# A change to a kernel

A Trainium2 kernel in raw Bass. Each change is traced through the code before it is run; then its result is given, and at the end why.

## The inputs

From the reference program:

~~~python
D_MODEL = 2048
BATCH = 1
SEQ = 256
DEPTH = 1
CHUNK = 64
PLE_DIM = 256
ATT_HEAD_DIM = 64
ATT_HEADS = D_MODEL // ATT_HEAD_DIM
ATT_KV_HEADS = ATT_HEADS // 8
WINDOW = 128
WIN_CHUNKS = WINDOW // CHUNK
ROPE_THETA = 10000.0
ATT_WIDTH = ATT_HEADS * ATT_HEAD_DIM
ATT_KV_WIDTH = ATT_KV_HEADS * ATT_HEAD_DIM
DN_KEY_DIM = 128
DN_VAL_DIM = 128
DN_HEADS = D_MODEL // DN_VAL_DIM
DN_QK_WIDTH = DN_HEADS * DN_KEY_DIM
DN_V_WIDTH = DN_HEADS * DN_VAL_DIM
DN_CONV_CH = 2 * DN_QK_WIDTH + DN_V_WIDTH
CONV_WIDTH = 4
D_FF = ((8 * D_MODEL + 3 * 256 - 1) // (3 * 256)) * 256
IN_SPLITS = (ATT_WIDTH, ATT_KV_WIDTH, ATT_KV_WIDTH, DN_QK_WIDTH, DN_QK_WIDTH, DN_V_WIDTH,
             DN_V_WIDTH, DN_HEADS, DN_HEADS, D_MODEL, D_MODEL)
IN_IS_VALUE = (False, False, True, False, False, True, False, False, False, False, False)
IN_WIDTH = sum(IN_SPLITS)
LN_EPS = 1e-5
RMS_EPS = 1e-6
L2_EPS = 1e-6
DEEPNORM_ALPHA = (2.0 * DEPTH) ** 0.25
~~~

The reference program's inputs, by name, type and shape:

~~~text
x: float32 [1, 256, 2048]
p: float32 [1, 1, 256, 256]
w_in: float32 [1, 2048, 14880]
b_in: float32 [1, 14880]
att_sinks: float32 [1, 32]
dn_conv_w: float32 [1, 4, 6144]
dn_a_log: float32 [1, 16]
dn_dt_bias: float32 [1, 16]
dn_norm_g: float32 [1, 128]
w_br_att: float32 [1, 2048, 2048]
w_br_dn: float32 [1, 2048, 2048]
w_out: float32 [1, 2048, 2048]
ln_mix_g: float32 [1, 2048]
ln_mix_b: float32 [1, 2048]
w_ffn_gate: float32 [1, 2048, 5632]
w_ffn_up: float32 [1, 2048, 5632]
w_ffn_down: float32 [1, 5632, 2048]
w_ple_gate: float32 [1, 2048, 2048]
b_ple_gate: float32 [1, 2048]
w_ple_proj: float32 [1, 256, 2048]
ln_ffn_g: float32 [1, 2048]
ln_ffn_b: float32 [1, 2048]
~~~

## The kernel

This version passes the check below. Parts that the changes do not touch are left out, as marked.

~~~python
from contextlib import ExitStack
import numpy as np
import concourse.bass as bass
from concourse import mybir
F32 = mybir.dt.float32
F32R = mybir.dt.float32r
I32 = mybir.dt.int32
ALU = mybir.AluOpType
ACT = mybir.ActivationFunctionType
AX = mybir.AxisListType
ds = bass.ds
P = 128
T = 256
TT = T // P
# ... lines 15 to 18 left out
HEADS = 16
PAIRS = HEADS // 2
# ... lines 21 to 25 left out
LN_EPS, RMS_EPS, L2_EPS = 1e-5, 1e-6, 1e-6
# ... lines 27 to 29 left out
LAST_AT = {1 + c * 54 // 30: c for c in range(31)}
# ... lines 31 to 53 left out
C_IDENT, C_CAUSAL = 0, 128
# ... lines 55 to 62 left out
C_KEEP = C_ONE + 8
C_CUM, C_ONES = C_KEEP, C_KEEP + 128
C_END = C_KEEP + 256
ONCE = {
    "scalar_setup": ("wdb_hi", "ealog", "bcol", "p_hi", "eneg", "yabs", "eabs", "eg", "kdecs"),
    "vector_setup": ("wdb_lo", "k_rot", "dbda_cols", "taps_in", "p_lo", "halves", "sinks_in", "dbda_rows", "dt_sum",
                     "graw", "gcol_in", "gsums_out", "pad_zero", "nbeg"),
    "tensor_setup": ("set_cols", "dbda", "dbda_t", "gsums", "k_cols"),
# ... lines 71 to 82 stand in the diff
def constants():
# ... lines 84 to 87 left out
    c[:, C_CAUSAL:C_CAUSAL + P] = np.where(i <= j, 0.0, -BIG)
# ... lines 89 to 117 left out
def build(nc, A, out):
    ctx = ExitStack()
    with ctx:
        at = [nc.sbuf_base + (-nc.sbuf_base) % 32]
        def place(name, shape, dtype=F32, where=None):
            size = 4
            for n in shape[1:]:
                size *= n
            size += -size % 32
            top = at if where is None else where
            if size >= 1024:
                top[0] += -top[0] % 512
            off = top[0]
            top[0] += size
            assert off + size <= nc.sbuf_usable_end, (name, off, size)
            return nc.alloc_sbuf_tensor_at(name, shape, dtype, offset=off)
# ... lines 134 to 148 left out
        cst = place("cst", [P, C_KEEP])
# ... lines 150 to 152 left out
        beta = place("beta", [P, TT, HEADS])
# ... lines 154 to 159 stand in the diff
        pl = place("pl", [P, 2, T], F32R)
        at[0] += -at[0] % 512
        ws_at = at[0]
        cq = place("cq", [P, 2, T])
        ck = place("ck", [P, 2, T])
# ... lines 165 to 167 left out
        G = place("G", [P, 4, P])
        Em = place("Em", [P, 4, P])
        AT = place("AT", [P, 4, P])
        Tm = place("Tm", [P, 4, P])
        Um = place("Um", [P, 4, P])
        tmp = place("tmp", [P, 4, P])
        QKT = place("QKT", [P, 4, P])
        bv = place("bv", [P, 4, P])
        kd = place("kd", [P, 2, P])
# ... lines 177 to 182 left out
        VU = place("VU", [P, 3, 4, 32])
# ... lines 184 to 190 left out
        pTE = place("pTE", [P, 512], where=o)
        pTO = place("pTO", [P, 512], where=o)
# ... lines 193 to 246 left out
        dense = ctx.enter_context(nc.psum_tensor("dense", [P, 4, 512], F32))
        C = ctx.enter_context(nc.psum_tensor("chain", [P, 4, 512], F32))
        sems = {}
        def sem(name):
            name = ONCE_OF[name][0] if name in ONCE_OF else name
            if name not in sems:
                sems[name] = ctx.enter_context(nc.semaphore(name))
            return sems[name]
        one = cst[:, C_ONE:C_ONE + 1]
        last_mask = cst[:, C_LAST:C_LAST + 64]
        def quadrant(q):
            return slice(32 * q, 32 * q + 32)
# ... lines 259 to 262 left out
        def four(m):
            return m.unsqueeze(1).to_broadcast([P, 4, P])
        def per_pair(m, p):
            return m[:, :, ds(2 * p, 2)].rearrange("p t h -> p h t")
        def by_head(m):
            return m.rearrange("p (h t) -> p h t", h=2)
        def each(m, n):
            return m.unsqueeze(2).to_broadcast([P, n, P])
        def flat(m):
            return m.rearrange("p a b -> p (a b)")
# ... lines 273 to 297 left out
        def _(sp):
# ... lines 299 to 373 left out
                sp.dma_start(out[0][t * P:(t + 1) * P, c], res[:, t, c]).then_inc(sem("stored"), 16)
# ... lines 375 to 380 stand in the diff
            b_in = A["b_in"][0]
# ... lines 382 to 399 left out
            def decay_in(p):
                for h in range(2):
                    pool.dma_start(G[:, 2 * h:2 * h + 2, :].rearrange("p t c -> p (t c)"),
                                   grow[2 * p + h:2 * p + h + 1].rearrange("o t c -> o (t c)").unsqueeze(1).to_broadcast(
                                       [1, P, T])).then_inc(sem("G_in"), 16)
            pool.wait_ge(sem("pad_zero"), due("pad_zero"))
            pool.memset(VU[:, 1], 0.0)
# ... lines 407 to 409 left out
            pool.memset(Um[:], 0.0).then_inc(sem("y_zero"), 1)
            def unit_blocks(p):
# ... lines 412 to 424 stand in the diff
                    pool.wait_ge(sem("qrot"), PAIRS + 1)
                    pool.wait_ge(sem("kvS"), PAIRS + 1)
                else:
                    pool.wait_ge(sem("gate_sum"), n - 1)
                pool.dma_start(gbias2[:, n % 2, :], b_in[GA + 512 * n:GA + 512 * n + 512].partition_broadcast(P)).then_inc(
# ... lines 430 to 435 stand in the diff
                gate_bias(n)
# ... lines 437 to 444 left out
        def _(pe):
# ... lines 446 to 479 left out
            def x_to_cols(b):
# ... lines 481 to 484 left out
                for k in range(2):
                    for t in range(TT):
                        tr = pe.transpose(C[:, b % 4, (2 * k + t) * P:(2 * k + t) * P + P],
                                          xrow[:, t, (2 * b + k) * P:(2 * b + k) * P + P], ident[:])
                tr.then_inc(sem("x_cols"), 1)
            pe.wait_ge(sem("kS_zero"), 1)
# ... lines 491 to 511 left out
            for k in range(2):
                for t in range(TT):
                    tr = pe.transpose(C[:, 3, (2 * k + t) * P:(2 * k + t) * P + P], prow[:, t, k * P:k * P + P], ident[:])
# ... lines 515 to 552 left out
            for g in range(KV):
                for t in range(TT):
# ... lines 555 to 575 stand in the diff
                tr.then_inc(sem("k_rows"), 1)
            def v_to_rows(p):
                pe.wait_ge(sem("silv"), p + 1)
                for h in range(2):
                    for t in range(TT):
                        tr = pe.transpose(C[:, 3, (2 * h + t) * P:(2 * h + t) * P + P], cv[:, h, t * P:t * P + P], ident[:])
                tr.then_inc(sem("v_rows"), 1)
            def q_to_rows(p):
                pe.wait_ge(sem("QKm"), p + 1)
                for x in range(4):
                    tr = pe.transpose(C[:, 1, x * P:x * P + P], cq[:, x // 2, (x % 2) * P:(x % 2) * P + P], ident[:])
                tr.then_inc(sem("q_rows"), 1)
            def inv_level(p, n):
# ... lines 589 to 594 stand in the diff
                for x in range(4):
                    if n < 5:
                        mm = pe.matmul(vu[:, :, x, :], Ym[:, x, :], VU[:, :, x, :], start=True, stop=True)
                    else:
                        mm = pe.matmul(vu[:, 0, x, :], Yz[:, 0, x, :], VU[:, 2, x, :], start=True, stop=True)
                mm.then_inc(sem("x_prod"), 1)
            def inv_last_y(p):
                pe.wait_ge(sem("t_rows"), p + 1)
                for x in range(4):
                    mm = pe.matmul(C[:, 2, x * CH:x * CH + CH], AT[:, x, :], Tm[:, x, 0:CH], start=True, stop=True)
                mm.then_inc(sem("y_prod"), 1)
            def inv_last_x(p):
                pe.wait_ge(sem("y_out"), nth("y_out", 6, p))
                pe.wait_ge(sem("u_other"), p + 1)
                pe.wait_ge(sem("q_eps"), p + 1)
                for x in range(4):
                    mm = pe.matmul(C[:, 1, x * CH:x * CH + CH], Yz[:, 1, x, :], Um[:, x, CH:P], start=True, stop=True)
                mm.then_inc(sem("xt_prod"), 1)
# ... lines 613 to 630 left out
                mm.then_inc(sem("o_prod"), 1)
# ... lines 632 to 639 left out
                pe.wait_ge(sem("qdec"), p + 1)
# ... lines 641 to 644 left out
                mm.then_inc(sem("o_prod"), 1)
            def o_to_cols(p):
                pe.wait_ge(sem("o_scaled"), p + 1)
                for x in range(4):
                    tr = pe.transpose(C[:, 1, x * P:x * P + P], tmp[:, x, :], ident[:])
                tr.then_inc(sem("o_cols"), 1)
            def att_q(i, chain):
# ... lines 652 to 654 left out
                for u in range(4):
                    tr = pe.transpose(C[:, 3, u * P:u * P + P], qr[:].rearrange("p h d -> p (h d)")[:, u * P:u * P + P], ident[:])
                tr.then_inc(sem("q_cols"), 1)
# ... lines 658 to 667 left out
                mm.then_inc(sem("scores"), 1)
# ... lines 669 to 681 stand in the diff
                        mm = pe.matmul(C[64 * b:64 * b + 64, 3, n * T:n * T + T], vS[:, n, :], m[:, b * T:b * T + T],
                                       start=True, stop=True)
# ... lines 684 to 702 stand in the diff
                    scan_s(p, att)
                elif k == 20:
                    scan_ks(p)
                elif k == 22:
# ... lines 707 to 712 stand in the diff
                elif k in (6, 8):
# ... lines 714 to 720 left out
            def mixer_turn(i, chain):
                pos = Pos(4 * U_LOOP, 32, i)
                for k in range(32):
                    s = k // 8
                    if k % 8 == 0:
                        if s == 0 and chain:
                            pe.wait_ge(sem("joined"), 4 * i - 1)
                        elif s == 1:
                            pe.wait_ge(sem("joined"), 4 * i) if chain else pe.wait_ge(sem("rows_out"), 5)
                        elif s == 2:
                            pe.wait_ge(sem("joined"), 4 * i + 1)
# ... lines 732 to 739 stand in the diff
                mixer_turn(i, True)
            for n in range(64):
                c = n // 16
                if n == 0:
                    pe.wait_ge(sem("joined"), 4 * PAIRS - 1)
                elif n == 16:
                    pe.wait_ge(sem("joined"), 4 * PAIRS)
                elif n % 16 == 0:
                    pe.wait_ge(sem("gate_sum"), c - 1)
# ... lines 749 to 754 stand in the diff
                    if c == 0 and k % 2 == 0:
# ... lines 756 to 761 left out
            def merged_to_cols(c):
                pe.wait_ge(sem("prod"), c + 5)
                for b in range(2 * c, 2 * c + 2):
                    if b >= 4:
                        pe.wait_ge(sem("m_lo"), b - 3)
                    for k in range(2):
                        for t in range(TT):
                            tr = pe.transpose(C[:, b % 4, (2 * k + t) * P:(2 * k + t) * P + P],
# ... lines 770 to 798 left out
            def h1_to_cols(b):
# ... lines 800 to 803 left out
                for k in range(2):
                    for t in range(TT):
                        tr = pe.transpose(dense[:, b % 2, (2 * k + t) * P:(2 * k + t) * P + P],
# ... lines 807 to 859 left out
        def _(act):
# ... lines 861 to 910 left out
            act.activation(kdecs[:], st[:, 6], ACT.Exp).then_inc(sem("kdecs"), 1)
            act.wait_ge(sem("k_cols"), due("k_cols"))
            act.wait_ge(sem("k_zero"), 1)
            for g in range(KV):
                c0 = (g % 2) * T
                act.activation(kTall[:, 2 * g, 64:192], C[:, 1 + g // 2, c0:c0 + 128],
                               ACT.Copy).then_inc(sem("kT_out"), 1)
                act.activation(kTall[:, 2 * g + 1, :], C[:, 1 + g // 2, c0 + 64:c0 + 256],
                               ACT.Copy).then_inc(sem("kT_out"), 1)
            def pad_in(i, s):
                for f in range(2):
                    if f == 0:
# ... lines 923 to 925 left out
                        elif not isinstance(i, int):
# ... lines 927 to 929 left out
                    r = act.activation(pad[:, f, 3:T + 3], dense[:, 2 * ((s + 1) % 2) + f, 0:T], ACT.Identity,
# ... lines 931 to 948 stand in the diff
                    for f in range(2):
                        r = act.activation(zb[:, f, :], dense[:, f, 0:T], ACT.Identity,
                                           bias=bcol[:, ds(48 + f + 2 * p, 1)])
                    r.then_inc(sem("evicted"), 1)
# ... lines 953 to 980 stand in the diff
                    act.wait_ge(sem("q_rows"), p + 1)
                    act.wait_ge(sem("k_sum"), p + 1)
                    for x in range(4):
                        r = act.activation(tmp[:, x, :], C[:, 1, x * P:x * P + P], ACT.Square, accum_out=row[:, 10, x:x + 1])
                    r.then_inc(sem("q_sum"), 1)
                    act.wait_ge(sem("q_sum"), p + 1)
                    act.activation(row[:, 7, :], row[:, 10, :], ACT.Identity, bias=epsc[:, 2:3],
                                   scale=RMS_EPS * P).then_inc(sem("q_eps"), 1)
                elif k == 6:
                    act.wait_ge(sem("joined"), 4 * p + 4)
                    act.activation(flat(tmp[:]), flat(zb[:]), ACT.Tanh, scale=0.5).then_inc(sem("tanh"), 1)
                elif k in (18, 21):
                    c = (k - 18) // 3
                    act.wait_ge(sem("w_prod"), nth("w_prod", c, p))
                    for h in range(2):
                        x = 2 * h + c
                        r = act.activation(w[:, c, h, :], C[:, 2, h * P:h * P + P], ACT.Copy, scale=row[:, 2, x:x + 1])
                    r.then_inc(sem("w_out"), 1)
                elif k in (20, 22):
# ... lines 1000 to 1005 stand in the diff
                                           accum_out=row[:, 6, x:x + 1])
                    if c == 1:
                        r.then_inc(sem("o_sum"), 1)
            def inverse_k(k, p):
                if k in (5, 7, 9, 11, 13):
                    n = (k - 5) // 2
# ... lines 1012 to 1017 stand in the diff
                        r = act.activation(Um[quadrant(q), :, quadrant(q + 1)],
                                           C[quadrant(q), 0, 0:P].rearrange("p (x c) -> p x c", x=4), ACT.Copy)
                    r.then_inc(sem("u_other"), 1)
            def att_k(k, i):
                if k == 5:
                    act.wait_ge(sem("q_cols"), i + 1)
                    act.activation(qT[:].rearrange("p n u c -> p u n c"),
                                   C[:, 3, :].rearrange("p (u n c) -> p u n c", u=4, n=2),
                                   ACT.Copy).then_inc(sem("qTc"), 1)
                elif k == 10:
                    act.wait_ge(sem("scores"), 2 * i + 2)
                    act.activation(flat(sO[:]), C[:, 3, :], ACT.Copy).then_inc(sem("sO"), 1)
                elif k in (11, 12):
# ... lines 1031 to 1033 left out
                    for r in range(4):
                        q = 4 * n + r
                        a = act.activation(m[:, r, :], m[:, r, :], ACT.Exp, bias=sm[:, 2, q:q + 1], scale=ATT_SCALE,
                                           accum_out=sm[:, 4, q:q + 1])
                    if n == 0:
                        act.activation(sm[:, 5, :], sm[:, 3, :], ACT.Exp).then_inc(sem("exps"), 1)
# ... lines 1040 to 1050 stand in the diff
                                   C[:, 3, :].rearrange("p (n u c) -> p u n c", n=2, u=4),
                                   ACT.Copy).then_inc(sem("att_out"), 1)
            def mixer_turn(i, chain):
                pos = Pos(4 * U_LOOP + LEAD, 32, i)
                for k in range(32):
# ... lines 1056 to 1071 stand in the diff
                act.wait_ge(sem("gate_sum"), n + 1)
                act.activation(gate_rows(n), gate_rows(n), ACT.Tanh, scale=0.5).then_inc(sem("gate"), 1)
            def merged_hi(b):
                act.wait_ge(sem("m_cols"), b + 1)
                act.activation(xh[:, 2 * b:2 * b + 2, :], two(C[:, b % 4, :]), ACT.Copy,
                               scale=0.5).then_inc(sem("m_hi"), 1)
            for n in range(64):
# ... lines 1079 to 1085 stand in the diff
                        act.wait_ge(sem("on"), 8)
                    m = bh[:, 2 * b:2 * b + 2, :]
                    act.activation(m.rearrange("p u (t c) -> p u t c", t=TT), att_cols(b),
                                   ACT.Copy).then_inc(sem("b_hi"), 1)
# ... lines 1090 to 1136 left out
            for n in range(72):
# ... lines 1138 to 1142 left out
                if n in (20, 36, 52, 71):
                    g = (20, 36, 52, 71).index(n)
                    act.wait_ge(sem("pgate"), g + 1)
                    act.activation(flat(pg[:, g % 2]), flat(pg[:, g % 2]), ACT.Tanh,
                                   scale=0.5).then_inc(sem("ptanh"), 1)
# ... lines 1148 to 1169 left out
        def _(dve):
# ... lines 1171 to 1315 left out
            def conv(i, k):
# ... lines 1317 to 1320 left out
                dst = (cq, ck, cv)[s][:, f, :]
                if n % 8 == 0:
                    dve.wait_ge(sem("evicted"), 4 * i + s + 1)
                    b0 = 2 * ((s + 1) % 2)
                    dve.tensor_tensor(pad[:, :, 3:T + 3], pad[:, :, 3:T + 3], dense[:, b0:b0 + 2, T:2 * T],
                                      ALU.add).then_inc(sem("joined"), 1)
# ... lines 1327 to 1332 left out
                if j == 0:
                    dve.tensor_scalar(dst, src, tap, None, ALU.mult).then_inc(sem(name), 1)
# ... lines 1335 to 1368 stand in the diff
                dve.tensor_tensor(Ym[:].rearrange("p x (q c) -> p x q c", q=4),
                                  Vt[:].unsqueeze(2).to_broadcast([P, 4, 4, 32]), level_mask(n),
                                  ALU.mult).then_inc(sem("y_out"), 1)
            def inverse_k(k, p):
                if k in (5, 7, 9, 11):
                    n = (k - 5) // 2
                    dve.wait_ge(sem("vu_out"), nth("vu_out", n, p))
                    level_matrix(p, n + 1, flat(VU[:, 0]))
                elif k == 13:
                    dve.wait_ge(sem("vu_out"), nth("vu_out", 4, p))
                    for q in range(0, 4, 2):
                        a = dve.transpose(Yz[quadrant(q + 1), 0, :, quadrant(q)], flat(VU[quadrant(q), 1]))
                    a.then_inc(sem("y_out"), 1)
                elif k == 14:
                    for q in range(2):
                        dve.transpose(Tm[quadrant(q), :, quadrant(q)], flat(VU[quadrant(q), 2]))
                elif k == 15:
                    dve.wait_ge(sem("x_prod"), nth("x_prod", 5, p))
                    dve.transpose(Tm[quadrant(1), :, quadrant(0)], C[quadrant(0), 0, 0:P]).then_inc(sem("t_rows"), 1)
            def chain_k(k, p):
                if k == 0:
                    dve.wait_ge(sem("tanh"), nth("tanh", 2, p))
                    dve.scalar_tensor_tensor(flat(cv[:]), flat(QKT[:]), 1.0, flat(cv[:]), ALU.add,
                                             ALU.mult).then_inc(sem("silv"), 1)
                elif k == 1:
                    dve.wait_ge(sem("E"), p + 1)
# ... lines 1395 to 1417 stand in the diff
                                             ALU.mult).then_inc(sem("silz"), 1)
                elif k == 4:
                    dve.wait_ge(sem("evicted"), 4 * p + 4)
                    dve.tensor_tensor(zb[:], zb[:], dense[:, 0:2, T:2 * T], ALU.add).then_inc(sem("joined"), 1)
                    inverse_root("length", row[:, 1, :], row[:, 4, :], p)
                    dve.tensor_tensor(row[:, 5, :], row[:, 4, :], row[:, 1, :], ALU.mult).then_inc(sem("k_len"), 1)
                elif k == FIRST:
                    dve.wait_ge(sem("packed"), p + 1)
# ... lines 1426 to 1428 left out
                    level_matrix(p, 0, flat(VU[:, 0]))
                elif k == 6:
                    dve.wait_ge(sem("k_len"), p + 1)
                    dve.wait_ge(sem("v_copied"), p + 1)
                    dve.tensor_tensor(bv[:], bv[:], each(row[:, 5, :], 4), ALU.mult).then_inc(sem("bv"), 1)
                    dve.wait_ge(sem("egb"), p + 1)
                    dve.tensor_tensor(qd[:], cq[:, :, P:T], qd[:], ALU.mult).then_inc(sem("qdec"), 1)
                elif k == 7:
                    dve.wait_ge(sem("qdec"), p + 1)
                elif k == 16:
                    dve.wait_ge(sem("y_prod"), p + 1)
                    dve.tensor_tensor(Yz[:, 1, :, 0:CH], C[:, 2, 0:T].rearrange("p (x s) -> p x s", x=4),
                                      four_of(last_mask), ALU.mult).then_inc(sem("y_out"), 1)
                elif k == 17:
                    dve.wait_ge(sem("xt_prod"), p + 1)
                    dve.tensor_scalar(Um[0:CH, :, CH:P], C[0:CH, 1, 0:T].rearrange("p (x s) -> p x s", x=4), 1.0, None,
                                      ALU.mult).then_inc(sem("u_last"), 1)
                elif k == 19:
                    dve.wait_ge(sem("s_prod"), p + 1)
                    dve.tensor_scalar(flat(S[:]), C[:, 0, 0:T], 1.0, None, ALU.mult).then_inc(sem("state"), 1)
# ... lines 1449 to 1458 left out
                    dve.tensor_tensor(row[:, 8, :], row[:, 6, :], row[:, 7, :], ALU.add).then_inc(sem("o_eps"), 1)
                elif k == 23:
                    dve.wait_ge(sem("o_eps"), p + 1)
# ... lines 1462 to 1467 left out
                                             ALU.mult, ALU.mult).then_inc(sem("on"), 1)
            def att_k(k, i):
# ... lines 1470 to 1487 left out
                elif k in (12, 13):
# ... lines 1489 to 1491 left out
                    dve.tensor_tensor(sm[:, 6, c], sm[:, 4, c], sm[:, 5, c], ALU.add).then_inc(sem("row_sum"), 1)
                    dve.wait_ge(sem("row_sum"), 2 * i + n + 1)
                    dve.reciprocal(sm[:, 7, c], sm[:, 6, c]).then_inc(sem("row_inv"), 1)
                    dve.wait_ge(sem("row_inv"), 2 * i + n + 1)
                    m = (sE, sO)[n]
                    dve.tensor_tensor(m[:], m[:], sm[:, 7, c].unsqueeze(2).to_broadcast([P, 4, P]),
# ... lines 1498 to 1504 stand in the diff
                ts = flat(sO[:]).rearrange("p (h c) -> p h c", c=32)
                cos = cst[:, ds(C_COS + 32 * t, 32)].unsqueeze(1).to_broadcast([P, 16, 32])
                sin = cst[:, ds(C_SIN + 32 * t, 32)].unsqueeze(1).to_broadcast([P, 16, 32])
# ... lines 1508 to 1513 left out
                dve.tensor_tensor(qr[:, :, 32:64], tc[:, :, 1], ts[:, :, 0], ALU.add).then_inc(sem("qrot"), 1)
            def keys_values(i, j):
                if i >= 0 if isinstance(i, int) else True:
                    dve.wait_ge(sem("pv"), i + 1)
                for b in range(2):
                    R = slice(64 * b, 64 * b + 64)
                    dve.tensor_scalar(kS[R, b, :], kTall[R, ds(j, 1), :].rearrange("p o n -> p (o n)"), 1.0, None,
                                      ALU.mult)
                dve.tensor_scalar(vS[:], vall[:, ds(j, 1), :, :].rearrange("p o n d -> p (o n) d"), 1.0, None,
                                  ALU.mult).then_inc(sem("kvS"), 1)
            def mixer_turn(i, chain):
                pos = Pos(4 * U_LOOP + LEAD, 32, i)
# ... lines 1526 to 1531 stand in the diff
                        rotate(i, (i + 1) % PAIRS)
                    elif k == 21:
                        keys_values(i, (i + 1) % PAIRS)
                    qk_front(k, i)
                    conv(i, k)
# ... lines 1537 to 1543 stand in the diff
            rotate(-1, 0)
            keys_values(-1, 0)
            mixer_turn(0, False)
            with dve.Fori(1, PAIRS) as i:
# ... lines 1548 to 1552 left out
            def gate_sum(n):
                y = group_of(n, 4 * (U_GA if n < 4 else U_GB))
                dve.wait_ge(sem(f"bias_in{n % 2}"), 16 * (n // 2 + 1))
                if n == 0:
                    dve.wait_ge(sem("att_out"), PAIRS)
# ... lines 1558 to 1562 left out
            def att_gated(c):
# ... lines 1564 to 1566 left out
                dve.scalar_tensor_tensor(g, g, 1.0, y, ALU.add, ALU.mult).then_inc(sem("prod"), 1)
            def dn_gated(c):
# ... lines 1569 to 1571 left out
                dve.scalar_tensor_tensor(g, g, 1.0, y, ALU.add, ALU.mult).then_inc(sem("branch_d"), 1)
                dve.wait_ge(sem("branch_d"), c + 1)
                dve.wait_ge(sem("prod"), c + 1)
                dve.tensor_tensor(gate_rows(c), gate_rows(c), g, ALU.add).then_inc(sem("prod"), 1)
# ... lines 1576 to 1579 left out
                                         ALU.subtract).then_inc(sem("m_lo"), 1)
# ... lines 1581 to 1588 stand in the diff
                    dve.tensor_tensor(bl[:, 2 * b:2 * b + 2, :].rearrange("p u (t c) -> p u t c", t=TT), att_cols(b),
# ... lines 1590 to 1775 left out
~~~

## The check

Each version is built for the chip and then run in the instruction-level simulator with its race detector on. The run must end, and the outputs must be finite and agree with the reference within bounds. A version can fail by a data race, a semaphore race, a deadlock, NaN or inf, wrong values, a read of memory that it has not written, or a refusal by the build. The simulator fills memory that was never written with NaN and refuses most reads of bytes that still belong to an earlier tile.

## Change 1, to the kernel above

~~~diff
--- before.py
+++ after.py
@@ -71,12 +71,16 @@
 }
 ONCE_OF = {name: (kind, n + 1) for kind, names in ONCE.items() for n, name in enumerate(names)}
 FIRST = 32
+STAGE = {0: 0, 1: 1, 2: 2, 3: 3, 6: 4, 7: 5, 8: 6, 10: 8, 20: 18, 21: 19, 22: 20, 23: 21, 24: 22, 25: 23, 28: 26, 29: 27}
+LEVEL = {0: FIRST, 2: 5, 4: 7, 6: 9, 8: 11, 11: 13, 12: 14, 13: 15, 15: 16, 16: 17}
 def stage_at(k):
-    return k if k < 4 else k - 3 if k >= 19 else k - 2 if 6 <= k < 18 else FIRST if k == 5 else None
+    return STAGE.get(k)
+def level_at(k):
+    return LEVEL.get(k)
 def due(name, v=1):
     return ONCE_OF[name][1] if name in ONCE_OF else v
 SERIES = {"tanh": (0, 4), "y_out": (0, 7), "x_prod": (0, 6), "vu_out": (0, 5), "w_prod": (0, 2), "w_out": (0, 2),
-          "o_prod": (0, 2), "length": (0, 11), "rms": (0, 11)}
+          "o_prod": (0, 2), "length": (0, 3), "rms": (0, 3)}
 def nth(name, n, p):
     first, count = SERIES[name]
     return count * p + n - first + 1
@@ -154,6 +158,7 @@
         kdecs = place("kdecs", [P, TT, HEADS])
         gneg = place("gneg", [P, TT, HEADS])
         row = place("row", [P, 16, 4])
+        power = place("power", [P, 4])
         ghalf = place("ghalf", [P, 1])
         sinks = place("sinks", [P, PAIRS, 8])
         ph = place("ph", [P, 2, T], F32R)
@@ -375,6 +380,7 @@
             sp.wait_ge(sem("stored"), 16 * 2 * TT)
         @block.gpsimd
         def _(pool):
+            pool.memset(power[:], -0.5)
             pool.memset(kS[:], 0.0).then_inc(sem("kS_zero"), 1)
             pool.memset(kTall[:].rearrange("p (g t) n -> p g t n", t=TT)[:, :, 0, 0:64], 0.0).then_inc(sem("k_zero"), 1)
             pool.memset(vall[:].rearrange("p (g t) n d -> p g t n d", t=TT)[0:64, :, 0, 0, :], 0.0).then_inc(sem("v_zero"), 1)
@@ -412,13 +418,28 @@
                 if p:
                     pool.wait_ge(sem("u_last"), p)
                 pool.tensor_copy(VU[:, 2], four_of(cst[:, C_UNIT:C_UNIT + 32])).then_inc(sem("seed"), 1)
+            def power_of(name, ready, x, y, p):
+                pool.wait_ge(sem(ready), p + 1)
+                pool.tensor_tensor(y, x, power[:], ALU.pow).then_inc(sem(f"{name}_power"), 1)
+            def causal(p):
+                pool.wait_ge(sem("G_in"), 32 * p + 32)
+                if p:
+                    pool.wait_ge(sem("ATc"), p)
+                    pool.wait_ge(sem("QKm"), p)
+                pool.tensor_tensor(Em[:], G[:], four(cst[:, C_CAUSAL:C_CAUSAL + P]), ALU.add).then_inc(sem("am"), 1)
+            pool.wait_ge(sem("kS_zero"), 1)
             decay_in(0)
+            unit_blocks(0)
+            causal(0)
             for p in range(PAIRS):
-                unit_blocks(p)
+                power_of("length", "k_eps", row[:, 1, :], row[:, 4, :], p)
                 if p + 1 < PAIRS:
+                    pool.wait_ge(sem("egb"), p + 1)
                     pool.wait_ge(sem("am"), p + 1)
-                    pool.wait_ge(sem("egb"), p + 1)
                     decay_in(p + 1)
+                    causal(p + 1)
+                    unit_blocks(p + 1)
+                    power_of("rms", "o_eps", row[:, 8, :], row[:, 9, :], p)
             def gate_bias(n):
                 if n < 2:
                     pool.wait_ge(sem("att_out"), PAIRS)
@@ -430,6 +451,8 @@
                     sem(f"bias_in{n % 2}"), 16)
             for n in range(6):
                 gate_bias(n)
+                if n == 3:
+                    power_of("rms", "o_eps", row[:, 8, :], row[:, 9, :], PAIRS - 1)
             pool.wait_ge(sem("b_lo"), 8)
             pool.dma_start(res[:], A["x"][0].rearrange("(t p) n -> p t n", p=P)).then_inc(sem("res_in"), 16)
             for n in range(6, 8):
@@ -555,21 +578,20 @@
                     tr = pe.transpose(C[:, 1 + g // 2, (2 * (g % 2) + t) * P:(2 * (g % 2) + t) * P + P],
                                       krot[:, t, g].rearrange("p a d -> p (a d)"), ident[:])
             tr.then_inc(sem("k_cols"), 1)
-            def kk_qk(p):
-                pe.wait_ge(sem("silk"), p + 1)
-                if not isinstance(p, int) or p:
-                    pe.wait_ge(sem("on"), p)
+            def kk(p):
                 for x in range(4):
                     c = slice((x % 2) * P, (x % 2) * P + P)
                     mm = pe.matmul(C[:, 0, x * P:x * P + P], ck[:, x // 2, c], ck[:, x // 2, c], start=True, stop=True)
                 mm.then_inc(sem("KK"), 1)
+            def qk(p):
                 pe.wait_ge(sem("silq"), p + 1)
-                pe.wait_ge(sem("am"), p + 1)
+                pe.wait_ge(sem("ATc"), p + 1)
                 for x in range(4):
                     c = slice((x % 2) * P, (x % 2) * P + P)
                     mm = pe.matmul(C[:, 1, x * P:x * P + P], ck[:, x // 2, c], cq[:, x // 2, c], start=True, stop=True)
                 mm.then_inc(sem("QKp"), 1)
             def k_to_rows(p):
+                pe.wait_ge(sem("silk"), p + 1)
                 for h in range(2):
                     for t in range(TT):
                         tr = pe.transpose(C[:, 2, (2 * h + t) * P:(2 * h + t) * P + P], ck[:, h, t * P:t * P + P], ident[:])
@@ -589,6 +611,7 @@
                 pe.wait_ge(sem("y_out"), nth("y_out", n, p))
                 if n == 0:
                     pe.wait_ge(sem("seed"), p + 1)
+                    pe.wait_ge(sem("beside"), p + 1)
                 if n:
                     pe.wait_ge(sem("vu_out"), nth("vu_out", n - 1, p))
                 vu = C[:, 0, 0:384].rearrange("p (v x c) -> p v x c", v=3, x=4)
@@ -669,13 +692,13 @@
             def att_turn(i, n):
                 pe.wait_ge(sem("prob"), 2 * i + n + 1)
                 if n == 1:
-                    pe.wait_ge(sem("pTE"), i + 1)
+                    pe.wait_ge(sem("p_cols"), 2 * i + 1)
                 m = sE if n == 0 else sO
                 for r in range(4):
                     tr = pe.transpose(C[:, 3, r * P:r * P + P], m[:, r, :], ident[:])
-                tr.then_inc(sem(f"pt{n}"), 1)
+                tr.then_inc(sem("p_turned"), 1)
             def att_pv(i):
-                pe.wait_ge(sem("pTO"), i + 1)
+                pe.wait_ge(sem("p_cols"), 2 * i + 2)
                 for n in range(2):
                     m = pTE if n == 0 else pTO
                     for b in range(2):
@@ -684,19 +707,11 @@
                 mm.then_inc(sem("pv"), 1)
             def chain_stage(k, p, att):
                 if k == 0:
-                    kk_qk(p)
-                elif k == 1:
-                    k_to_rows(p)
+                    qk(p)
                 elif k == 2:
                     v_to_rows(p)
                 elif k == 4:
                     q_to_rows(p)
-                elif k in (5, 7, 9, 11, 13, 15):
-                    inv_level(p, (k - 5) // 2)
-                elif k == 16:
-                    inv_last_y(p)
-                elif k == 17:
-                    inv_last_x(p)
                 elif k in (18, 21):
                     scan_w(p, (k - 18) // 3)
                 elif k == 19:
@@ -707,6 +722,18 @@
                     scan_o(p)
                 elif k == 26:
                     o_to_cols(p)
+            def level_stage(k, p):
+                if k in (5, 7, 9, 11, 13, 15):
+                    inv_level(p, (k - 5) // 2)
+                elif k == 16:
+                    inv_last_y(p)
+                elif k == 17:
+                    inv_last_x(p)
+            def key_stage(k, i):
+                if k == 28:
+                    k_to_rows(i)
+                elif k == 29:
+                    kk(i)
             def att_stage(k, i, chain):
                 if k == 5:
                     att_q(i, chain)
@@ -732,8 +759,10 @@
                         elif s == 3:
                             pe.wait_ge(sem("joined"), 4 * i + 2)
                     cols_quarter(pos, k, k % 8, 2 * ((s + 1) % 2))
+                    key_stage(k, i)
                     if chain:
                         chain_stage(stage_at(k), i - 1, True)
+                        level_stage(level_at(k), i - 1)
                     att_stage(k - ATT_LAG, i, chain)
             mixer_turn(0, False)
             with pe.Fori(1, PAIRS) as i:
@@ -749,6 +778,7 @@
                 rows_quarter(Pos(4 * U_GA), n, n % 16, 16, 2 * ((c + 1) % 2), xh, xl)
                 if n in LAST_AT:
                     chain_stage(stage_at(LAST_AT[n]), PAIRS - 1, False)
+                    level_stage(level_at(LAST_AT[n]), PAIRS - 1)
             for c in range(4):
                 pe.wait_ge(sem("gate_sum"), c + 3) if c < 2 else pe.wait_ge(sem("prod"), c - 1)
                 for k in range(16):
@@ -931,18 +961,35 @@
                                        bias=bcol[:, ds(16 * s + f + 2 * i, 1)])
                 r.then_inc(sem("evicted"), 1)
             def qk_front(k, i):
-                if k == 26:
-                    act.wait_ge(sem("conv0"), 2 * i + 2)
-                    act.activation(flat(Em[:]), flat(cq[:]), ACT.Tanh, scale=0.5).then_inc(sem("tanh"), 1)
-                elif k == 27:
-                    act.wait_ge(sem("conv1"), 2 * i + 2)
-                    act.activation(flat(AT[:]), flat(ck[:]), ACT.Tanh, scale=0.5).then_inc(sem("tanh"), 1)
-                elif k == 31:
+                if k == 12:
                     act.wait_ge(sem("am"), i + 1)
                     for x in range(4):
                         h, t = x // 2, x % 2
                         r = act.activation(Em[:, x, :], Em[:, x, :], ACT.Exp, bias=gneg[:, t, ds(h + 2 * i, 1)])
                     r.then_inc(sem("E"), 1)
+                elif k == 18:
+                    act.wait_ge(sem("conv0"), 2 * i + 2)
+                    act.activation(flat(tmp[:]), flat(cq[:]), ACT.Tanh, scale=0.5).then_inc(sem("tanh"), 1)
+                elif k == 25:
+                    act.wait_ge(sem("conv1"), 2 * i + 2)
+                    act.activation(flat(AT[:]), flat(ck[:]), ACT.Tanh, scale=0.5).then_inc(sem("tanh"), 1)
+                elif k == 29:
+                    act.wait_ge(sem("k_rows"), i + 1)
+                    for x in range(4):
+                        r = act.activation(w[:, x // 2, x % 2, :], C[:, 2, x * P:x * P + P], ACT.Square,
+                                           accum_out=row[:, 0, x:x + 1])
+                    r.then_inc(sem("k_sum"), 1)
+                elif k == 31:
+                    if isinstance(i, int):
+                        act.wait_ge(sem("y_zero"), 1)
+                    act.wait_ge(sem("ATc"), i + 1)
+                    for q in range(4):
+                        R = quadrant(q)
+                        r = act.activation(VU[R, 0], AT[R, :, R], ACT.Copy)
+                    r.then_inc(sem("packed"), 1)
+                    for q in range(0, 4, 2):
+                        r = act.activation(VU[quadrant(q), 1], AT[quadrant(q), :, quadrant(q + 1)], ACT.Copy, scale=-1.0)
+                    r.then_inc(sem("beside"), 1)
             def chain_k(k, p):
                 if k == 0:
                     act.wait_ge(sem("quarter_done"), 4 * U_LOOP + 32 + 32 * p)
@@ -953,28 +1000,12 @@
                     act.wait_ge(sem("conv2"), 2 * p + 2)
                     act.activation(flat(QKT[:]), flat(cv[:]), ACT.Tanh, scale=0.5).then_inc(sem("tanh"), 1)
                 elif k == 1:
-                    act.wait_ge(sem("k_rows"), p + 1)
-                    for x in range(4):
-                        r = act.activation(tmp[:, x, :], C[:, 2, x * P:x * P + P], ACT.Square, accum_out=row[:, 0, x:x + 1])
-                    r.then_inc(sem("k_sum"), 1)
                     act.wait_ge(sem("G_in"), 32 * p + 32)
                     act.activation(qd[:], G[:].rearrange("p (h t) c -> p h t c", t=TT)[:, :, 1, :],
                                    ACT.Exp).then_inc(sem("egb"), 1)
                 elif k == 2:
                     act.activation(k1[:], ck[:, :, P:T], ACT.Copy).then_inc(sem("k1"), 1)
-                elif k == 14:
-                    act.wait_ge(sem("vu_out"), nth("vu_out", 4, p))
-                    for q in range(4):
-                        R = quadrant(q)
-                        act.activation(Um[R, :, R], VU[R, 2], ACT.Copy)
                 elif k == 3:
-                    act.wait_ge(sem("ATc"), p + 1)
-                    for q in range(4):
-                        R = quadrant(q)
-                        r = act.activation(VU[R, 0], AT[R, :, R], ACT.Copy)
-                    for q in range(0, 4, 2):
-                        r = act.activation(VU[quadrant(q), 1], AT[quadrant(q), :, quadrant(q + 1)], ACT.Copy, scale=-1.0)
-                    r.then_inc(sem("packed"), 1)
                     act.wait_ge(sem("v_rows"), p + 1)
                     act.activation(flat(bv[:]), C[:, 3, :], ACT.Copy, scale=0.5).then_inc(sem("v_copied"), 1)
                 elif k == 5:
@@ -1000,6 +1031,8 @@
                     c = (k - 20) // 2
                     act.wait_ge(sem("o_prod"), nth("o_prod", c, p))
                     act.wait_ge(sem("silz"), p + 1)
+                    if not isinstance(p, int):
+                        act.wait_ge(sem("silq"), p + 2)
                     for h in range(2):
                         x = 2 * h + c
                         r = act.activation(tmp[:, x, :], C[:, 3, x * P:x * P + P], ACT.Square, scale=float(P) ** -0.5,
@@ -1012,6 +1045,11 @@
                     act.wait_ge(sem("x_prod"), nth("x_prod", n, p))
                     act.activation(VU[:].rearrange("p v x c -> p (v x c)"), C[:, 0, 0:384],
                                    ACT.Copy).then_inc(sem("vu_out"), 1)
+                elif k == 14:
+                    act.wait_ge(sem("vu_out"), nth("vu_out", 4, p))
+                    for q in range(4):
+                        R = quadrant(q)
+                        act.activation(Um[R, :, R], VU[R, 2], ACT.Copy)
                 elif k == 15:
                     act.wait_ge(sem("t_rows"), p + 1)
                     for q in range(0, 4, 2):
@@ -1040,11 +1078,11 @@
                     else:
                         a.then_inc(sem("exps"), 1)
                 elif k == 13:
-                    act.wait_ge(sem("pt0"), i + 1)
-                    act.activation(pTE[:], C[:, 3, :], ACT.Copy).then_inc(sem("pTE"), 1)
+                    act.wait_ge(sem("p_turned"), 2 * i + 1)
+                    act.activation(pTE[:], C[:, 3, :], ACT.Copy).then_inc(sem("p_cols"), 1)
                 elif k == 14:
-                    act.wait_ge(sem("pt1"), i + 1)
-                    act.activation(pTO[:], C[:, 3, :], ACT.Copy).then_inc(sem("pTO"), 1)
+                    act.wait_ge(sem("p_turned"), 2 * i + 2)
+                    act.activation(pTO[:], C[:, 3, :], ACT.Copy).then_inc(sem("p_cols"), 1)
                 elif k == 15:
                     act.wait_ge(sem("pv"), i + 1)
                     act.activation(qbuf[:, ds(i, 1), :].rearrange("p o (u n c) -> p (o u) n c", u=4, n=2),
@@ -1056,16 +1094,15 @@
                     split(pos, k)
                     if chain:
                         chain_k(stage_at(k), i - 1)
-                        if k == 31:
-                            act.wait_ge(sem("on"), i)
                     if k in (9, 17, 25):
                         pad_in(i, k // 8 - 1)
                     att_k(k - ATT_LAG, i)
                     qk_front(k, i)
                     if chain:
-                        inverse_k(stage_at(k), i - 1)
+                        inverse_k(level_at(k), i - 1)
+                if chain:
+                    act.wait_ge(sem("on"), i)
             mixer_turn(0, False)
-            act.wait_ge(sem("y_zero"), 1)
             with act.Fori(1, PAIRS) as i:
                 mixer_turn(i, True)
             def gate_tanh(n):
@@ -1079,7 +1116,7 @@
                 split(Pos(4 * U_GA + LEAD), n)
                 if n in LAST_AT:
                     chain_k(stage_at(LAST_AT[n]), PAIRS - 1)
-                    inverse_k(stage_at(LAST_AT[n]), PAIRS - 1)
+                    inverse_k(level_at(LAST_AT[n]), PAIRS - 1)
                 if n >= 56:
                     b = n - 56
                     if b == 0:
@@ -1335,34 +1372,39 @@
                 else:
                     dve.scalar_tensor_tensor(dst, src, tap, dst, ALU.mult, ALU.add).then_inc(sem(name), 1)
             def qk_front(k, i):
-                if k in (27, 28):
-                    th, dst, name = ((Em, cq, "silq"), (AT, ck, "silk"))[k - 27]
-                    dve.wait_ge(sem("tanh"), nth("tanh", k - 27, i))
+                if k in (19, 26):
+                    n = (19, 26).index(k)
+                    th, dst, name = ((tmp, cq, "silq"), (AT, ck, "silk"))[n]
+                    dve.wait_ge(sem("tanh"), nth("tanh", n, i))
                     dve.scalar_tensor_tensor(flat(dst[:]), flat(th[:]), 1.0, flat(dst[:]), ALU.add,
                                              ALU.mult).then_inc(sem(name), 1)
-                elif k == 29:
-                    dve.wait_ge(sem("G_in"), 32 * i + 32)
-                    dve.wait_ge(sem("silq"), i + 1)
-                    dve.tensor_tensor(Em[:], G[:], four(cst[:, C_CAUSAL:C_CAUSAL + P]), ALU.add).then_inc(sem("am"), 1)
+                elif k == 30:
+                    dve.wait_ge(sem("k_sum"), i + 1)
+                    dve.tensor_scalar(row[:, 1, :], row[:, 0, :], 4 * L2_EPS, None, ALU.add).then_inc(sem("k_eps"), 1)
+                    dve.wait_ge(sem("k_eps"), i + 1)
+                    dve.reciprocal(row[:, 3, :], row[:, 1, :]).then_inc(sem("k_inv"), 1)
+                    dve.wait_ge(sem("k_inv"), i + 1)
+                    dve.tensor_tensor(by_head(row[:, 2, :]), per_pair(beta, i), by_head(row[:, 3, :]),
+                                      ALU.mult).then_inc(sem("b_scale"), 1)
+                elif k == 31:
+                    dve.wait_ge(sem("KK"), i + 1)
+                    dve.wait_ge(sem("E"), i + 1)
+                    dve.wait_ge(sem("b_scale"), i + 1)
+                    for x in range(4):
+                        a = dve.scalar_tensor_tensor(out=AT[:, x, :], in0=C[:, 0, P * x:P * x + P], scalar=row[:, 2, x:x + 1],
+                                                     in1=Em[:, x, :], op0=ALU.mult, op1=ALU.mult)
+                    a.then_inc(sem("ATc"), 1)
+                    dve.tensor_tensor(kd[:], C[:, 2, :].rearrange("p (h t c) -> p h t c", h=2, t=TT)[:, :, 0, :],
+                                      each(kdecs[:, 0, ds(2 * i, 2)], 2), ALU.mult).then_inc(sem("kdec"), 1)
             def inverse_root(name, x, y, p):
-                def step():
-                    made[0] += 1
-                    return sem(name)
-                def made_so_far():
-                    dve.wait_ge(sem(name), nth(name, made[0] - 1, p))
-                made = [0]
                 h = row[:, 12, :]
-                dve.tensor_scalar(h.bitcast(I32), x.bitcast(I32), 1, None, ALU.arith_shift_right).then_inc(step(), 1)
-                made_so_far()
-                dve.tensor_scalar(y.bitcast(I32), h.bitcast(I32), -1.0, 1597463007.0, ALU.mult, ALU.add).then_inc(step(), 1)
-                for _ in range(3):
-                    made_so_far()
-                    dve.tensor_tensor(h, y, y, ALU.mult).then_inc(step(), 1)
-                    made_so_far()
-                    dve.scalar_tensor_tensor(h, h, -0.5, x, ALU.mult, ALU.mult).then_inc(step(), 1)
-                    made_so_far()
-                    dve.scalar_tensor_tensor(y, h, 1.5, y, ALU.add, ALU.mult).then_inc(step(), 1)
-                made_so_far()
+                dve.wait_ge(sem(f"{name}_power"), p + 1)
+                dve.tensor_tensor(h, y, y, ALU.mult).then_inc(sem(name), 1)
+                dve.wait_ge(sem(name), nth(name, 0, p))
+                dve.scalar_tensor_tensor(h, h, -0.5, x, ALU.mult, ALU.mult).then_inc(sem(name), 1)
+                dve.wait_ge(sem(name), nth(name, 1, p))
+                dve.scalar_tensor_tensor(y, h, 1.5, y, ALU.add, ALU.mult).then_inc(sem(name), 1)
+                dve.wait_ge(sem(name), nth(name, 2, p))
             def level_matrix(p, n, v):
                 dve.transpose(flat(Vt[:]), v).then_inc(sem("v_turned"), 1)
                 dve.wait_ge(sem("v_turned"), 5 * p + n + 1)
@@ -1395,23 +1437,6 @@
                     dve.wait_ge(sem("QKp"), p + 1)
                     dve.wait_ge(sem("silv"), p + 1)
                     dve.tensor_tensor(flat(QKT[:]), C[:, 1, :], flat(Em[:]), ALU.mult).then_inc(sem("QKm"), 1)
-                    dve.wait_ge(sem("k_sum"), p + 1)
-                    dve.tensor_scalar(row[:, 1, :], row[:, 0, :], 4 * L2_EPS, None, ALU.add).then_inc(sem("k_eps"), 1)
-                    dve.wait_ge(sem("k_eps"), p + 1)
-                    dve.reciprocal(row[:, 3, :], row[:, 1, :]).then_inc(sem("k_inv"), 1)
-                    dve.wait_ge(sem("k_inv"), p + 1)
-                    dve.tensor_tensor(by_head(row[:, 2, :]), per_pair(beta, p), by_head(row[:, 3, :]),
-                                      ALU.mult).then_inc(sem("b_scale"), 1)
-                elif k == 2:
-                    dve.wait_ge(sem("KK"), p + 1)
-                    dve.wait_ge(sem("b_scale"), p + 1)
-                    for x in range(4):
-                        a = dve.scalar_tensor_tensor(out=AT[:, x, :], in0=C[:, 0, P * x:P * x + P], scalar=row[:, 2, x:x + 1],
-                                                     in1=Em[:, x, :], op0=ALU.mult, op1=ALU.mult)
-                    a.then_inc(sem("ATc"), 1)
-                    dve.wait_ge(sem("k_sum"), p + 1)
-                    dve.tensor_tensor(kd[:], C[:, 2, :].rearrange("p (h t c) -> p h t c", h=2, t=TT)[:, :, 0, :],
-                                      each(kdecs[:, 0, ds(2 * p, 2)], 2), ALU.mult).then_inc(sem("kdec"), 1)
                 elif k == 8:
                     dve.wait_ge(sem("tanh"), nth("tanh", 3, p))
                     dve.scalar_tensor_tensor(flat(zb[:]), flat(tmp[:]), 1.0, flat(zb[:]), ALU.add,
@@ -1498,7 +1523,7 @@
                                       ALU.mult).then_inc(sem("prob"), 1)
             def rotate(i, j):
                 if i >= 0 if isinstance(i, int) else True:
-                    dve.wait_ge(sem("pt1"), i + 1)
+                    dve.wait_ge(sem("p_turned"), 2 * i + 2)
                 t = j % TT
                 q = qbuf[:, ds(j, 1), :].rearrange("p o (h c) -> p (o h) c", c=32)
                 tc = flat(sE[:]).rearrange("p (h c) -> p h c", c=32)
@@ -1526,6 +1551,7 @@
                 for k in range(32):
                     split(pos, k)
                     if chain:
+                        chain_k(level_at(k), i - 1)
                         chain_k(stage_at(k), i - 1)
                     att_k(k - ATT_LAG, i)
                     if k == 20:
@@ -1537,7 +1563,7 @@
                     if k == 31:
                         conv(i, 32)
                     if chain:
-                        inverse_k(stage_at(k), i - 1)
+                        inverse_k(level_at(k), i - 1)
             dve.wait_ge(sem("kT_out"), 8)
             dve.wait_ge(sem("v_moved"), 48)
             dve.wait_ge(sem("kS_zero"), 1)
@@ -1581,8 +1607,9 @@
             for n in range(64):
                 split(Pos(4 * U_GA + LEAD), n)
                 if n in LAST_AT:
+                    chain_k(level_at(LAST_AT[n]), PAIRS - 1)
                     chain_k(stage_at(LAST_AT[n]), PAIRS - 1)
-                    inverse_k(stage_at(LAST_AT[n]), PAIRS - 1)
+                    inverse_k(level_at(LAST_AT[n]), PAIRS - 1)
                 if n >= 56:
                     b = n - 56
                     dve.wait_ge(sem("b_hi"), b + 1)
~~~

### Trace

1. Hunks in order.
 - Tables: `STAGE`, `LEVEL`, `level_at`; `SERIES` "length" and "rms" shrink to 3.
 - `power` [P,4], 32 bytes in SBUF.
 - Pool: memset of `power`; `power_of`, `causal` (Em, semaphore `am`), a reordered pair loop, and the last rms power after `gate_bias(3)`.
 - PE: `kk` and `qk` split; `silk` wait moved to `k_to_rows`; `beside` wait; `p_turned`/`p_cols` replace four names; `key_stage` at k=28, 29.
 - ACT `qk_front`: Exp of Em at 12, tanh into tmp at 18 and AT at 25, key squares into `w` at 29, packing at 31. `chain_k` loses the key squares and the packing; the `silq` wait joins the o squares; the `on` wait moves to the turn's end.
 - DVE: silq at 19, silk at 26, key scaling at 30, ATc and kd at 31; one Newton step; `chain_k(level_at)` and `inverse_k(level_at)`.

2. Tables. Stages: 6→4, 7→5, 8→6, 10→8, 20→18, 21→19, 22→20, 23→21, 24→22, 25→23, 28→26. Levels: 0→FIRST, 2→5, 4→7, 6→9, 8→11, 11→13, 12→14, 13→15, 15→16, 16→17. Stage 7 of DVE only waited for `qdec` in `chain_k`; stage 9 was a level. `LAST_AT` covers c=0..30, so 29→27 is reached. DVE's `k == 14` and `15` sit in `inverse_k`, 16 and 17 in `chain_k`, which is called with `level_at`. `chain_k(level_at(k))` runs before `chain_k(stage_at(k))`. No number is in both tables' values, so nothing runs twice. Complete.

3. Is `power` filled before its first read? The memset is on Pool without an increment, but `memset(kS).then_inc(kS_zero)` follows and Pool waits `kS_zero` before the loop. The Trainium skill's GPSIMD page says core k serves the same 16 partitions of each instruction, in its own order, so the memset is finished on each core before the later one. Pool `tensor_tensor` uses SBUF operands only. Closed.

4. Length power count. For p=0, `k_eps` reaches 1 from DVE k=30 of turn 0. Pool reads `row[:,1]`, writes `row[:,4]`, raises `length_power` to 1. DVE stage 4 of turn 1 waits 1 and runs three steps; `nth("length",2,0)`=3, and for p=7 the last is 24. The `rms` series has the same counts. The next `k_eps` write of `row[:,1]` at k=30 follows the Newton read at k=6 on DVE, ordered by `length` waits. Arguments: `inverse_root("length", row[:,1], row[:,4], p)` matches. For rms, x is `row[:,8]` and y `row[:,9]` in Pool; the DVE call stands in omitted lines 1462 to 1467. Pool writes `row[:,9]` for p+1 after `o_eps` p+2, which DVE raises after the previous pair's `on`; the read of y is older on DVE but completion is ordered through later waits.

5. Pool order against deadlock. Loop p=0: `power_of(length)`, wait `egb` 1, `am` 1, `decay_in(1)`, `causal(1)`, `unit_blocks(1)`, `power_of(rms,0)`. `egb` 1 is ACT stage 1 in turn 1. `causal(1)` waits `ATc` 1 (turn 0, k=31) and `QKm` 1 (DVE stage 1, turn 1). `am` 2 is needed by ACT k=12 in turn 1, after k=1. `unit_blocks(1)` waits `u_last` 1 (DVE level 17 at k=16 in turn 1). Rms power 1 waits `o_eps` at stage 22, k=24. Then p=1: `length` needs `k_eps` 2 at k=30 of turn 1. DVE stage 23 at k=25 needs `rms_power` 1, already supplied. The order holds. The last: p=7 has no rms in the loop; it follows `gate_bias(3)`.

6. Does that last rms power wait on something that itself needs it? `gate_bias(n)` for n<2 waits `att_out` 8, `qrot` 9 and `kvS` 9; otherwise `gate_sum` n-1. For n=2, `gate_sum` ≥1; n=3, `gate_sum` ≥2. Reading the branches: n=0,1 use `att_out`, `qrot` and `kvS`; n=2 and 3 need gate_sum 1 and 2. PE's gate loop of 64 has c=n//16 and waits at n=32 for `gate_sum` 1 and n=48 for 2. Stage 23 of the last chain comes at `LAST_AT` c=25: n=1+25*54//30=46. DVE reaches n=46 with `split`; gate_sum(0), after n=16 plus lead, and gate_sum(1), after n=32 plus lead, must precede 46. PE at n=48 waits for gate_sum 2, so gate_sum(1) is issued around n=32 to 47 of DVE. Its place is in omitted lines 1590 to 1775.

7. Test that place. `split(Pos(4*U_GA+LEAD), n)` then chain, then only `n >= 56` work is printed in the DVE loop; a `gate_sum` call is not seen there, so it likely lies inside `split` or omitted text. PE at n=32 waits `gate_sum` 1, so calls must be interleaved with the chain, the first before PE passes 32. PE's rows for c=1 end at n=31, whereas `gate_sum(1)` must come before PE's n=48. If gate_sum(1) were after DVE's n=46, Pool would be stuck in `gate_bias(3)` and DVE in stage 23. The gate loop's `group_of(n, ...)` waits for finished quarters, so gate_sum(1) can follow PE's n=31. The deciding lines are left out.

8. Em. Pool writes Em for i+1 after `QKm` i+1 and `ATc` i+1, the two DVE readers. ACT exponentiates after `am`, and `E` orders DVE. G for the next pair is loaded after `egb` and `am`. Closed.

9. tmp for tanh at ACT k=18 in turn i. Earlier users in that turn: q squares at k=6 (ACT, same buffer), z tanh at k=8 read by DVE stage 8 at k=10 (`silz`). ACT at k=18 waits `conv0` 2i+2 from DVE; conv0's last tap is near the k=18 slot, after DVE's k=10, so DVE has issued silz. DVE levels at k=11 and later carry many waits, and the PSUM page gives strict FIFO. The o squares into tmp at k=22 wait `silq` p+2, the read of tmp at k=19. In the drain turn p is int, no such tanh. The last write of tmp by DVE (`on`) precedes `o_cols`, and ACT waits `on` i at turn end before the next k=6; PE transposes at k=28 read tmp, and the following q squares at k=6 wait `q_rows`, which PE issues later. Turn order is held.

10. `w` for key squares at ACT k=29. PE reads `w` in scan stages; `w_out` at k=20 and 23, scan_s at k=21, and the second, scan_o, at k=24. `k_rows` i+1 from PE at k=28 comes after those matmuls, which complete in order. PSUM bank 2: PE `k_to_rows` at 28 overwrites the w products read by ACT at 23. PE scan after `w_out` orders that. The `kd` write at k=31 overwrites PE's stationary read in scan_s at k=21; DVE's `KK` wait at 31 comes from PE's later matmul. Closed.

11. Bank 0: `kk` at k=29 overwrites S products, read by DVE stage 19 at k=21 and the state; PE's later scan waits `state`. Bank 2 stays intact until DVE's kd read: the first later write is inv_last_y or scan_w. inv_level(n=0) writes bank 0 and waits `y_out`, itself after ATc. Bank 1: `qk` waits `ATc`, whereas `o_to_cols` wrote bank 1 at k=28. Its reader is `o_cols` evacuation at stage 27, k=29 on ACT or DVE in omitted lines, and DVE's ATc at k=31 or ACT ordering must cover it. The removed `on` wait in PE was for `on` p. If ACT evacuates o_cols at k=29, `packed`/`beside` come later, but `qk` waits `ATc`, not these; ATc needs `b_scale`, hence `k_sum`, which ACT raises at its k=29 after `chain_k(27)` in the same trip. ACT is in order, so that read precedes k_sum. If DVE, it is before ATc. Closed either way.

12. VU and AT. ACT packs VU at k=31 after `ATc`; prior readers of VU are DVE at FIRST and in its transposes at levels 5 to 14 (k=0 to 12), PE levels and ACT's Um copy, all earlier with t_rows and x_prod waits. Pool's `unit_blocks` writes VU[:,2] for p+1 after `u_last`. AT tanh at k=25 overwrites AT that PE's `inv_last_y` read at k=15; `y_prod` reached DVE at k=15, `conv1` later. Does `vu` bank 0 hold? `inv_level(0)` writes after ATc reads. VU[:,1] zeros: ACT waits `y_zero` in turn 0, Pool's zeros being earlier. `y_zero` is raised before the loop. Closed.

13. `p_turned`: two increments per turn, 1 and 2 for i=0; n=1 waits `p_cols` 2i+1; pv waits 2i+2. rotate waits 2i+2. One raising engine per name. Closed.

14. Numerics: `pow` with -0.5 on positive x plus one Newton step is sound; `row[:,2]` uses reciprocal as before.

15. The riskiest accesses are the tmp tanh at k=18, closed by `conv0` following DVE's silz, and the Pool rms wait behind `gate_bias(3)`, whose deciding lines are not printed. No printed line leads to a failure, so the forecast is a pass with the Pool ordering as the residual risk.

Verdict before the run: it passes the check (chance of passing: 62 in 100).

### Result

The version deadlocked.

~~~text
DeadlockException: Deadlock detected!
simulate(): machine quiescent with 9 timeline(s) still parked — deadlock:
  Core 0: DVE waits for an instruction of its own.
  The program has branches, so an instruction said to be still to come may never run.
  Core 0: DVE is stuck at I-10148 (EventSemaphore, just before kernel.py:1409): qdec (Sem188) is 0 and must be >= 1. DVE I-10200 (TensorTensor, kernel.py:1460) would add 1, but comes 26 instructions after this wait, on the same engine; 1 more instruction would add to it.
  Core 0: SP is stuck at I-12463 (FusedRegOps, just before kernel.py:310): lo_ready (Sem111) is 123 and must be >= 124. DVE I-10102 (TensorTensor, kernel.py:1213) adds 1 on each pass of its loop, and DVE is stuck in that loop at I-10148; 657 more instructions would add to it.
  Core 0: PL is stuck at I-741 (TensorCopy, kernel.py:420): u_last (Sem137) is 0 and must be >= 1. DVE I-10362 (TensorScalarPtr, kernel.py:1469) would add 1, but comes 90 instructions after I-10148, where DVE is stuck; 1 more instruction would add to it.
  Core 0: ACT is stuck at I-7690 (Activation, kernel.py:1046): x_prod (Sem170) is 2 and must be >= 3. PE I-1956 (Matmult, kernel.py:620) adds 1 on each pass of its loop, and PE is stuck in that loop at I-2022; 11 more instructions would add t
~~~

## Trying a fix

DVE waits for `qdec` >= 1 while its own later TensorTensor would raise it. `LEVEL` maps 4 to 7, so `chain_k(level_at(4), i - 1)` enters DVE's `elif k == 7` branch and waits for `qdec` at k=4. The product that raises `qdec` is in branch 6, which `STAGE` puts at k=8. Before the change, 6 fell at k=8 and 7 at k=9. Behind DVE, ACT lacks its third `x_prod`, from level 9, since `inverse_k(7)` never makes the third `y_out`; Pool lacks `u_last`, from level 17; SP lacks `lo_ready`. The message is cut at ACT. The wait must follow the product; the end of branch 6 puts it there, and also ahead of the next writes of `cq`, likely the convolution from about k=9. No other printed level number meets a stage branch of DVE's `chain_k`.

~~~diff
--- before.py
+++ after.py
@@ -1459,5 +1459,4 @@
                     dve.wait_ge(sem("egb"), p + 1)
                     dve.tensor_tensor(qd[:], cq[:, :, P:T], qd[:], ALU.mult).then_inc(sem("qdec"), 1)
-                elif k == 7:
                     dve.wait_ge(sem("qdec"), p + 1)
                 elif k == 16:
~~~

The wait now directly follows the instruction that raises `qdec`, in both the loop and the drain, and level 7 runs only its `inverse_k` branch. The count p + 1 is unchanged and no space is added. The product's own waits, `k_len`, `v_copied` and `egb`, come from earlier stages. What remains is what the early stop hid: the last rms power behind `gate_bias(3)`, and the reuse of `tmp`, `Em` and the banks in later turns. Chance of passing: 68 in 100.

The patched version passed the check.

The run confirms that DVE gets past `qdec`; the patched version was not run on a chip. The patch cures the fault by putting the wait behind its increment. That the next writes of `cq` are the convolution from about k=9 guesses in part at left-out lines. PE has its own `qdec` wait, but that wait alone does not order DVE's next write of `cq` after the product's read.

## Why change 1 failed

The deciding rule comes from the code and the message: an in-order engine cannot wait for its own later increment. What protected these lines before the change was the old `stage_at`, which ran the branch with the wait one trip after the branch with the increment. A chip would likely hang as well: the Trainium skill describes VectorE's queue as strict FIFO and lists unsatisfiable semaphore waits as a cause of hangs. Not run on a chip.

The trace in hindsight. Step 2 went wrong. It listed `8→6` and `4→7`, then wrote "Stage 7 of DVE only waited for `qdec`", and closed with "Complete". It checked that each number had a trip, but not that a wait formerly one trip after its increment still came after it. Both branches were printed in the kernel. Step 15's "No printed line leads to a failure" was therefore false.

Step 2 also claimed "No number is in both tables' values, so nothing runs twice". The value 5 is in both (`7: 5`, `2: 5`). No printed DVE `chain_k` branch takes 5, and ACT and PE use separate functions for the two tables, so this shows no fault.

Step 5's "The order holds" followed Pool's waits without testing whether DVE could get past trip 4. The possible stall behind `gate_bias(3)` in steps 6, 7 and 15 also stands in the patched version, which differs only in where that wait stands; it ran to the end in the simulator.

Step 9 put ACT's q squares at k=6. They are in ACT's `elif k == 5:`, which `7: 5` places at trip 7; that is still before the z tanh at trip 8, so the slip shows no fault. Step 9 also named `on` for DVE's last write of `tmp` before `o_cols`. The printed `o_to_cols` waits for `o_scaled` before it transposes `tmp`, and the code that raises `o_scaled` is not printed. This slip shows no fault either.

To carry over. When a change splits one stage table into two with different trip numbers, place each engine's waits and increments by their new trips, and check that every wait on that engine's own semaphore still follows its increment.
